# A change to a kernel

A Trainium2 kernel in raw Bass. Each change is traced through the code before it is run; then its result is given, and at the end why.

## The inputs

From the reference program:

~~~python
D_MODEL = 2048
BATCH = 1
SEQ = 256
DEPTH = 1
N_META = 16
RWKV_HEAD = 64
RWKV_HEADS = D_MODEL // RWKV_HEAD
RWKV_DIM = RWKV_HEADS * RWKV_HEAD
DECAY_LORA = 96
ICL_LORA = 96
GATE_LORA = 256
DECAY_SCALE = math.exp(-0.5)
GN_EPS = 64e-5
POOL_WINDOWS = (2, 4, 8, 16)
POOL_GROUPS = len(POOL_WINDOWS)
POOL_DIM = D_MODEL // 2
POOL_GROUP_DIM = POOL_DIM // POOL_GROUPS
N_BRANCHES = 2
RWKV_SPLITS = (RWKV_DIM, RWKV_DIM, RWKV_DIM, DECAY_LORA, ICL_LORA, GATE_LORA)
RWKV_COLS = sum(RWKV_SPLITS)
IN_COLS = RWKV_COLS + POOL_DIM + N_BRANCHES * D_MODEL
PEER_HEADS = 8
PEER_TOPK = 16
N_KEYS = 128
N_EXPERTS = N_KEYS * N_KEYS
PEER_KEY_DIM = 256
PEER_HALF = PEER_KEY_DIM // 2
PEER_BLOCK = 128
DN_ALPHA = (2.0 * DEPTH) ** 0.25
DN_BETA = (8.0 * DEPTH) ** -0.25
LN_EPS = 1e-5
kernel_name = 'hybrid_rwkv7_pool_peer_deepnorm'
_drawn_inputs = setup_inputs
def setup_inputs(seed: int = 0) -> dict:
    key = jax.random.key(seed)
    ks = iter(jax.random.split(key, 40))
    nrm = lambda shape, scale: jax.random.normal(next(ks), shape, jnp.float32) * scale
    uni = lambda shape, lo, hi: jax.random.uniform(next(ks), shape, jnp.float32, lo, hi)
    L, D = DEPTH, D_MODEL
    return {
        'x': nrm((BATCH, SEQ, D), 1.0),
        'meta_tokens': nrm((N_META, D), 1.0),
        'ln_in_g': 1.0 + nrm((D,), 0.05),
        'ln_in_b': nrm((D,), 0.05),
        'w_in': nrm((L, D, IN_COLS), D ** -0.5),
        'mu_shift': uni((L, RWKV_COLS), 0.0, 1.0),
        'w0': uni((L, RWKV_DIM), -4.0, 2.0),
        'w_w2': nrm((L, DECAY_LORA, RWKV_DIM), DECAY_LORA ** -0.5),
        'a0': nrm((L, RWKV_DIM), 0.5),
        'w_a2': nrm((L, ICL_LORA, RWKV_DIM), ICL_LORA ** -0.5),
        'w_g2': nrm((L, GATE_LORA, RWKV_DIM), GATE_LORA ** -0.5),
        'k_k': 0.85 + nrm((L, RWKV_DIM), 0.05),
        'k_a': 1.0 + nrm((L, RWKV_DIM), 0.05),
        'r_k': nrm((L, RWKV_HEADS, RWKV_HEAD), 0.1),
        'gn_g': 1.0 + nrm((L, RWKV_DIM), 0.05),
        'gn_b': nrm((L, RWKV_DIM), 0.05),
        'w_pool': nrm((L, POOL_GROUPS, POOL_GROUP_DIM, POOL_GROUP_DIM), POOL_GROUP_DIM ** -0.5),
        'pool_scale': 1.0 + nrm((L, POOL_DIM), 0.1),
        'b_gate': nrm((L, N_BRANCHES, D), 0.1),
        'w_branch_a': nrm((L, RWKV_DIM, D), RWKV_DIM ** -0.5),
        'w_branch_b': nrm((L, POOL_DIM, D), POOL_DIM ** -0.5),
        'w_out': nrm((L, D, D), DN_BETA * D ** -0.5),
        'ln1_g': 1.0 + nrm((L, D), 0.05),
        'ln1_b': nrm((L, D), 0.05),
        'w_q_peer': nrm((L, D, PEER_HEADS * PEER_KEY_DIM), D ** -0.5),
        'sub_keys': nrm((L, 2, N_KEYS, PEER_HALF), PEER_HALF ** -0.5),
        'u_table': nrm((L, N_EXPERTS, D), D ** -0.5),
        'v_table': nrm((L, N_EXPERTS, D), DN_BETA),
        'ln2_g': 1.0 + nrm((L, D), 0.05),
        'ln2_b': nrm((L, D), 0.05),
    }
def setup_inputs(seed=0):
    import zlib
    import numpy as np
    out = dict(_drawn_inputs(seed))
    spreads = {}
    factors = {}
    for name, (base, spread) in spreads.items():
        noise = np.random.default_rng([zlib.crc32(name.encode()), seed]).standard_normal(out[name].shape)
        drawn = base * np.exp(spread * noise) if base else spread * noise
        out[name] = __import__('jax').numpy.asarray(drawn.astype(out[name].dtype))
    for name, factor in factors.items():
        out[name] = (out[name] * factor).astype(out[name].dtype)
    return out
~~~

## The kernel

This version passes the check below. Parts that the changes do not touch are left out, as marked.

~~~python
import concourse.bass as bass
from concourse import mybir
from contextlib import ExitStack
import numpy as np
F32 = mybir.dt.float32
I32 = mybir.dt.int32
U32 = mybir.dt.uint32
F32R = mybir.dt.float32r
ALU = mybir.AluOpType
ACT = mybir.ActivationFunctionType
AX = mybir.AxisListType
P = 128
D = 2048
KT = D // P
META = 16
SEQ = 256
T = META + SEQ
TT = SEQ // P
HEAD = 64
PAIRS = D // P
CH = 64
NCH = 5
TP = NCH * CH
# ... lines 24 to 29 left out
LORA0 = 3 * D
POOL0 = LORA0 + DECAY_LORA + ICL_LORA + GATE_LORA
POOL_DIM = D // 2
# ... lines 33 to 35 left out
TOPK = 16
# ... lines 37 to 78 left out
def wait(eng, sem, value):
    if not isinstance(value, int) or value > 0:
        eng.wait_ge(sem, value)
def leading_bits(nc, high, x):
    return nc.vector.tensor_copy(high.bitcast(F32R), x)
def rest_bits(eng, low, x, high):
    return eng.tensor_tensor(low.bitcast(F32R), x, high, ALU.subtract)
def split(nc, high, low, x):
    leading_bits(nc, high, x)
    nc.vector.drain()
    return rest_bits(nc.vector, low, x, high)
def product(nc, out, wts, x, start, stop):
    (wh, wl), (xh, xl) = wts, x
    for n, (a, b) in enumerate(((wh, xh), (wh, xl), (wl, xh))):
        mm = nc.tensor.matmul(out, a.bitcast(F32R), b.bitcast(F32R), start=start and n == 0, stop=stop and n == 2)
    return mm
def input_stage(k, w):
    nc = k.nc
    with ExitStack() as ctx:
        xm = k.sb("x_meta", [META, D], ctx=ctx)
        gam = k.sb("ln_in_gamma", [P, D], ctx=ctx)
        bet = k.sb("ln_in_beta", [P, D], ctx=ctx)
        raw = k.sb("raw_vectors", [P, 2, P], ctx=ctx)
# ... lines 102 to 114 left out
        def _(sp):
# ... lines 116 to 118 left out
            sp.dma_start(gam[:], w["ln_in_g"].rearrange("(a d) -> a d", a=1).to_broadcast((P, D))).then_inc(s_gb, 16)
            sp.dma_start(bet[:], w["ln_in_b"].rearrange("(a d) -> a d", a=1).to_broadcast((P, D))).then_inc(s_gb, 16)
            sp.dma_start(k.const[:], w["consts"]).then_inc(s_const, 16)
            src = w["w_in"][0].rearrange("(k p) c -> p k c", p=P)
# ... lines 123 to 125 left out
        def _(pool):
            mu = w["mu_shift"][0, 0:3 * D].rearrange("(r c) -> r c", c=P)
            nc.gpsimd.memset(raw[:], 0.0).then_inc(s_zero, 1)
# ... lines 129 to 131 left out
            rows += [w["r_k"][0].rearrange("(r two) c -> r (two c)", two=2)]
# ... lines 133 to 135 left out
            for r in rows:
                done = 0
                while done < r.shape[0]:
                    n = min(r.shape[0] - done, P - at % P)
                    pool.dma_start(raw[at % P:at % P + n, at // P, :], r[done:done + n, :]).then_inc(s_raw, 16)
# ... lines 141 to 146 left out
        def _(dve):
            def rest_of_tile(i):
                _, n, t0 = (tiles[1:] + tiles[:1])[i]
                for q in range(4):
                    g = 4 * i + q + 1
                    dve.wait_ge(s_out, g)
                    rest_bits(nc.vector, k.hT[:, 4 * q:4 * q + 4, t0:t0 + n], tp[q][:, 0:4 * n].rearrange("p (k t) -> p k t", k=4),
# ... lines 154 to 187 left out
        def _(act):
# ... lines 189 to 192 left out
            for i, (_, n, t0) in enumerate(tiles[1:] + tiles[:1]):
                for q in range(4):
                    g += 1
                    act.wait_ge(s_turn, g)
                    nc.scalar.copy(k.hT_high[:, 4 * q:4 * q + 4, t0:t0 + n].bitcast(F32R),
                                   tp[(g - 1) % 4][:, 0:4 * n].rearrange("p (k t) -> p k t", k=4)).then_inc(s_out, 1)
        @block.tensor
        def _(pe):
            pe.wait_ge(s_const, 16)
            pe.wait_ge(s_raw, 16 * n_dma)
            nc.tensor.transpose(pv[:, 0:P], raw[:, 0, :], ident)
            nc.tensor.transpose(pv[:, P:2 * P], raw[:, 1, :], ident).then_inc(s_pv, 1)
            g = 0
            for i, (x, n, _) in enumerate(tiles[1:] + tiles[:1]):
                pe.wait_ge(s_h, i + 1)
                for q in range(4):
                    g += 1
                    if g > 4:
                        pe.wait_ge(s_rest, g - 4)
                    for j in range(4):
                        mm = nc.tensor.transpose(tp[(g - 1) % 4][:, j * n:(j + 1) * n],
                                                 x[:, (4 * q + j) * P:(4 * q + j + 1) * P], ident[0:n, 0:n])
                    mm.then_inc(s_turn, 1)
def lora_stage(k, w):
    nc = k.nc
    with ExitStack() as ctx:
        raw = k.lora_raw
        wh, wt = (k.sb(f"lora_weights{n}", [P, KT, POOL0 - LORA0], ctx=ctx) for n in ("_high", "_rest"))
        pp = [k.ps(f"lora_project{i}", [P, T], ctx) for i in range(len(k.lora_tiles))]
        s_w, s_split = k.s_lora_w, k.sem("lora_split")
        s_mm, s_own, s_mix = k.sem("lora_projected"), k.sem("lora_own"), k.sem("lora_mixed")
        block = ctx.enter_context(nc.Block())
        @block.tensor
        def _(pe):
            for g in range(4):
                pe.wait_ge(s_split, g + 1)
                for i, (c0, n) in enumerate(k.lora_tiles):
                    for kt in range(4 * g, 4 * g + 4):
                        mm = product(nc, pp[i][0:n, :], [x[:, kt, c0 - LORA0:c0 - LORA0 + n] for x in (wh, wt)],
                                     (k.hT_high[:, kt, :], k.hT[:, kt, :]), kt == 0, kt == KT - 1)
                    if g == 3:
                        mm.then_inc(s_mm, 1)
        @block.vector
        def _(dve):
            for g in range(4):
                dve.wait_ge(s_w[g], 16)
                split(nc, *(x[:, 4 * g:4 * g + 4, :] for x in (wh, wt, raw))).then_inc(s_split, 1)
            for i, (_, n) in enumerate(k.lora_tiles):
                dve.wait_ge(s_own, i + 1)
                nc.vector.scalar_tensor_tensor(out=k.lora[0:n, i, 1:T], in0=pp[i][0:n, 0:T - 1], scalar=k.mu_lora[0:n, i:i + 1],
                                               in1=k.lora[0:n, i, 1:T], op0=ALU.mult, op1=ALU.add).then_inc(s_mix, 1)
        @block.scalar
        def _(act):
            for i, (_, n) in enumerate(k.lora_tiles):
                act.wait_ge(s_mm, i + 1)
                nc.scalar.activation(k.lora[0:n, i, :], pp[i][0:n, :], ACT.Copy, scale=k.om_lora[0:n, i:i + 1]).then_inc(s_own, 1)
            for i, f in ((0, ACT.Tanh), (2, ACT.Sigmoid), (3, ACT.Sigmoid)):
                act.wait_ge(s_mix, i + 1)
# ... lines 251 to 266 stand in the diff
    nc = k.nc
    with ExitStack() as ctx:
        sb = lambda name, shape: k.sb(name, shape, ctx=ctx)
# ... lines 270 to 276 stand in the diff
        r, kx, v = two("r", [P, TP]), two("k", [P, TP]), two("v", [P, TP])
        sg, am, cs, csm = sb("decay_sigmoid", [P, TP]), sb("rate", [P, TP]), sb("decay_sum", [P, TP]), sb("decay_sum_prev", [P, TP])
        pe_, pi, pm = sb("decay_prod", [P, TP]), sb("decay_prod_inv", [P, TP]), sb("decay_prod_prev", [P, TP])
        kn, sq, rn = sb("k_for_norm", [P, TP]), sb("k_square", [P, TP]), sb("k_rnorm", [P, TP])
        k2, t1, rk = sb("k_mixed", [P, TP]), sb("k_scale", [P, TP]), sb("r_k_prod", [P, TP])
        gate, bon = three("gate", [P, SEQ]), three("bonus", [P, SEQ])
        ast, rst = two("A_st", [P, NCH, CH]), two("R_st", [P, NCH, CH])
        bst, kst, vst = (sb(n, [P, NCH, CH]) for n in ("B_st", "K_st", "V_st"))
        ends = two("chunk_decay", [P, NCH])
        lt, xs, zs = (sb(n, [P, NCH, CH]) for n in ("LT_st", "X_st", "Z_st"))
        mt, ys = two("MT_st", [P, NCH, CH]), two("Y_st", [P, NCH, CH])
        rbt, rkt, tok = two("RBT_st", [P, 4, CH]), two("RKT_st", [P, 4, CH]), two("BKV_by_token", [P, 3 * NCH - 2, CH])
        rhs, u, spc, s = sb("rhs", [P, CH]), sb("U", [P, CH]), sb("S_decayed", [P, CH]), two("S", [P, CH])
        yc, ysq, rstd = sb("y", [P, SEQ]), sb("y_square", [P, SEQ]), sb("y_rstd", [P, SEQ])
        pr = [k.ps(f"project{i}", [P, 512], ctx) for i in range(2)]
        low = k.ps("low_rank", [P, 512], ctx)
# ... lines 293 to 299 stand in the diff
                 "done", "zero", "rst")
        q = {n: k.sem(f"r_{n}") for n in names}
        n_zero = 9
        ones = k.const[:, C_ONES:C_ONES + P]
        turn = k.const[:, C_IST:C_IST + CH]
        heads = (slice(0, HEAD), slice(HEAD, P))
        real = slice(PAD, TP)
        rhs_ps, u_ps, mean_ps, var_ps = ch[0][:, 0:CH], ch[0][:, CH:2 * CH], ch[0][:, 256:512], ch[0][:, 0:256]
        s_ps, y_ps = ch[1][:, 0:CH], ch[1][:, P:P + SEQ]
        def mask(c0, n):
            return k.const[:, c0:c0 + CH].rearrange("p (c t) -> p c t", c=1).to_broadcast((P, n, CH))
        def by_head(out, wts, x, start=True, stop=True):
            for h in heads:
                mm = nc.tensor.matmul(out[h], wts[h], x[h], start=start, stop=stop)
            return mm
        def by_token(par, n, c):
            return tok[par][:, n * (NCH - 1) + c, :]
# ... lines 317 to 323 stand in the diff
                        units[name](i, p, p % 2)
        W = w["w_in"][0].rearrange("(k p) c -> p k c", p=P)
        Wg = w["w_g2"][0].rearrange("(j p) c -> p j c", p=P)
        block = ctx.enter_context(nc.Block())
        @block.sync
# ... lines 329 to 336 stand in the diff
                    sp.dma_start(dst, src).then_inc(q["lora_w"], 16)
        @block.gpsimd
        def _(pool):
            for t in (*r, *kx, *v, sg, am):
                nc.gpsimd.memset(t[:, 0:PAD], 0.0).then_inc(q["zero"], 1)
            nc.gpsimd.memset(eps[:], GN_EPS).then_inc(q["zero"], 1)
        @block.tensor
        def _(pe):
            at = [0]
            def f(n, b, par):
                for _ in range(n):
                    i, kt = divmod(at[0], KT)
                    u, kh = divmod(at[0], HK)
                    if kt == 0:
                        wait(pe, q["shifted"], b * 3 + i - 1)
                    if kh == 0:
                        wait(pe, q["split"], b * 6 + u + 1)
                    mm = product(nc, pr[(3 * par + i) % 2][:, 0:T], (wh[u % 3][:, kh, :], wt[u % 3][:, kh, :]),
                                 (k.hT_high[:, kt, :], k.hT[:, kt, :]), kt == 0, kt == KT - 1)
                    if kh == HK - 1:
                        mm.then_inc(q["project"], 1)
                    at[0] = (at[0] + 1) % (3 * KT)
            def lw(_, p, par):
                wait(pe, q["lora_w"], p * 48 + 48)
                wait(pe, q["tok"], p * 2)
                wait(pe, q["bonr"], p)
                nc.tensor.matmul(low[:, 0:T], ww2[:], k.lora[0:DECAY_LORA, 0, :], start=True, stop=True).then_inc(q["lora_mm"], 1)
            def la(_, p, par):
                wait(pe, q["sig"], p * 3 + 1)
                nc.tensor.matmul(low[:, 0:T], wa2[:], k.lora[0:ICL_LORA, 1, :], start=True, stop=True).then_inc(q["lora_mm"], 1)
            def lg(_, p, par):
                wait(pe, q["sig"], p * 3 + 2)
                for j in range(2):
                    mm = nc.tensor.matmul(low[:, 0:SEQ], wg2[:, j, :], k.lora[:, 2 + j, META:T], start=(j == 0), stop=(j == 1))
                mm.then_inc(q["lora_mm"], 1)
            def nm(_, p, par):
                wait(pe, q["sig"], p * 3 + 3)
                wait(pe, q["ksq"], p + 1)
                nc.tensor.matmul(low[:, 0:TP], ones, sq[:], start=True, stop=True).then_inc(q["norm"], 1)
            def bo(_, p, par):
                wait(pe, q["nroot"], p + 1)
                wait(pe, q["rk"], p + 1)
                nc.tensor.matmul(low[:, 0:SEQ], ones, rk[:, CH:TP], start=True, stop=True).then_inc(q["bonus"], 1)
            def gr(_, p, par):
                wait(pe, q["st"], p + 1)
                wait(pe, q["kst"], p + 1)
                wait(pe, q["Y"], p * LEVELS)
                for n, lhs, rh in ((0, bst, ast[par]), (1, ast[par], bst), (2, kst, ast[par])):
                    for c in range(NCH):
                        mm = by_head(inv[n][:, c * CH:(c + 1) * CH], lhs[:, c, :], rh[:, c, :])
                    mm.then_inc(q["gram"], 1)
            def rb(_, p, par):
                wait(pe, q["rst"], p + 1)
# ... lines 390 to 393 left out
            def rk_(_, p, par):
# ... lines 395 to 408 left out
            def Z(i, p, par):
# ... lines 410 to 416 left out
                mm.then_inc(q["Z"], 1)
            def W_(i, p, par):
                wait(pe, q["Zst"], p * 5 + i)
                wait(pe, q["Y"], p * LEVELS + i)
                if i == 1:
                    wait(pe, q["rbr"], p * 2 + 2)
                    wait(pe, q["mtr"], p + 1)
                if i < LEVELS - 1:
                    for c in chunks(i):
                        mm = by_head(inv[2][:, c * CH:(c + 1) * CH], ys[par][:, c, :], zs[:, c, :])
                    mm.then_inc(q["W"], 1)
                for c in chunks(i):
                    mm = by_head(inv[1][:, c * CH:(c + 1) * CH], zs[:, c, :], ys[par][:, c, :])
                mm.then_inc(q["WT"], 1)
            def r_(c, p, par):
                if c == 0:
                    wait(pe, q["Y"], p * LEVELS + LEVELS)
                    wait(pe, q["tok"], p * 2 + 2)
                    wait(pe, q["vsqrt"], p)
                mm = by_head(rhs_ps, mt[par][:, c, :], by_token(par, 2, c), stop=(c == 0))
                if c:
                    wait(pe, q["S"], p * 4 + c)
                    mm = by_head(rhs_ps, ast[par][:, c, :], s[c % 2], start=False)
                mm.then_inc(q["rhs"], 1)
                if c > 1:
                    output(c - 1, par)
            def output(c, par):
                y = y_ps[:, (c - 1) * CH:c * CH]
                by_head(y, s[c % 2], rst[par][:, c, :], stop=False)
                by_head(y, by_token(par, 2, c), rkt[par][:, c - 1, :], start=False, stop=False)
                by_head(y, u, rbt[par][:, c - 1, :], start=False).then_inc(q["Yo"], 1)
            def u_(c, p, par):
                wait(pe, q["rhsc"], p * 5 + c + 1)
                by_head(u_ps, ys[par][:, c, :], rhs).then_inc(q["U"], 1)
            def s_(c, p, par):
                wait(pe, q["Uc"], p * 5 + c + 1)
                if c < NCH - 1:
                    if c == 0:
                        wait(pe, q["Yc"], p)
                    by_head(s_ps, by_token(par, 1, c), by_token(par, 2, c), stop=False)
                    by_head(s_ps, by_token(par, 0, c), u, start=False).then_inc(q["Snew"], 1)
                else:
                    output(c, par)
            def gm(_, p, par):
                wait(pe, q["Yc"], p + 1)
                nc.tensor.matmul(mean_ps, ones, yc[:], start=True, stop=True).then_inc(q["mean"], 1)
            def gv(_, p, par):
                wait(pe, q["sqr"], p + 1)
                nc.tensor.matmul(var_ps, ones, ysq[:], start=True, stop=True).then_inc(q["var"], 1)
            schedule({"f": f, "lw": lw, "la": la, "lg": lg, "nm": nm, "bo": bo, "gr": gr, "rb": rb, "rk": rk_, "t": t,
                      "Z": Z, "W": W_, "r": r_, "u": u_, "s": s_, "gm": gm, "gv": gv})
        @block.scalar
# ... lines 469 to 476 stand in the diff
                if i == 0:
                    wait(act, q["rm"], p + 1)
                    wait(act, q["st"], p - 1)
                    wait(act, q["rst"], p - 1)
                wait(act, q["project"], p * 6 + 2 * i + 2)
                nc.scalar.activation(t[:, real], pr[(3 * par + i) % 2][:, 0:T], ACT.Copy, scale=cur[par][:, o:o + 1]).then_inc(q["own"], 1)
            def kn_(_, p, par):
                wait(act, q["shifted"], p * 3 + 3)
                wait(act, q["st"], p)
                nc.scalar.activation(kn[:], kx[par][:], ACT.Copy, scale=cur[par][:, V_KK:V_KK + 1])
                wait(act, q["norm"], p)
                nc.scalar.activation(sq[:], kx[par][:], ACT.Square, scale=cur[par][:, V_KK:V_KK + 1]).then_inc(q["ksq"], 1)
            def lw(_, p, par):
                wait(act, q["csum"], p)
                wait(act, q["lora_mm"], p * 3 + 1)
                nc.scalar.activation(sg[:, real], low[:, 0:T], ACT.Tanh, scale=0.5, bias=cur[par][:, V_W0H:V_W0H + 1]).then_inc(q["sig"], 1)
            def la(_, p, par):
                wait(act, q["st"], p)
                wait(act, q["lora_mm"], p * 3 + 2)
                nc.scalar.activation(am[:, real], low[:, 0:T], ACT.Tanh, scale=0.5, bias=cur[par][:, V_A0H:V_A0H + 1]).then_inc(q["sig"], 1)
            def lg(_, p, par):
                wait(act, q["done"], p - 2)
                wait(act, q["lora_mm"], p * 3 + 3)
                nc.scalar.copy(gate[p % 3][:], low[:, 0:SEQ]).then_inc(q["sig"], 1)
            def ex(_, p, par):
                wait(act, q["endc"], p)
                wait(act, q["rst"], p)
                wait(act, q["csum"], p + 1)
                nc.scalar.activation(pe_[:], cs[:], ACT.Exp, scale=-DECAY)
                nc.scalar.activation(pi[:], cs[:], ACT.Exp, scale=DECAY)
                nc.scalar.activation(pm[:], csm[:], ACT.Exp, scale=-DECAY).then_inc(q["exps"], 1)
            def nm(_, p, par):
                wait(act, q["st"], p)
                wait(act, q["norm"], p + 1)
                nc.scalar.activation(rn[:], low[:, 0:TP], ACT.Sqrt).then_inc(q["nroot"], 1)
            def ab(_, p, par):
                wait(act, q["shifted"], p * 3 + 3)
                wait(act, q["tok"], p * 2)
                nc.scalar.copy(vst[:], c3(v[par][:])).then_inc(q["vst"], 1)
            def t(j, p, par):
                wait(act, q["tok_mm"], p * 2 + j + 1)
                n = min(8, 3 * NCH - 2 - 8 * j) * CH
                dst = tok[par][:].rearrange("p a b -> p (a b)")[:, 8 * j * CH:8 * j * CH + n]
                nc.scalar.copy(dst, low[:, 0:n]).then_inc(q["tok"], 1)
            def r_(c, p, par):
                wait(act, q["rhs"], p * 5 + c + 1)
                nc.scalar.copy(rhs[:], rhs_ps).then_inc(q["rhsc"], 1)
            def u_(c, p, par):
                wait(act, q["U"], p * 5 + c + 1)
                nc.scalar.copy(u[:], u_ps).then_inc(q["Uc"], 1)
            def y(_, p, par):
                wait(act, q["done"], p)
                wait(act, q["Yo"], p * 4 + 4)
                nc.scalar.copy(yc[:], y_ps).then_inc(q["Yc"], 1)
            def gm(_, p, par):
                wait(act, q["center"], p + 1)
                nc.scalar.activation(ysq[:], yc[:], ACT.Square).then_inc(q["sqr"], 1)
            def gv(_, p, par):
                wait(act, q["done"], p)
# ... lines 536 to 549 stand in the diff
            def e(i, p, par):
                m = (V_MUR, V_MUK, V_MUV)[i]
                t = (r, kx, v)[i][par][:, PAD + 1:]
                wait(dve, q["own"], p * 3 + i + 1)
                n.scalar_tensor_tensor(out=t, in0=pr[(3 * par + i) % 2][:, 0:T - 1], scalar=cur[par][:, m:m + 1], in1=t,
                                       op0=ALU.mult, op1=ALU.add).then_inc(q["shifted"], 1)
            def la(_, p, par):
                wait(dve, q["sig"], p * 3 + 1)
                n.tensor_scalar(sg[:, real], sg[:, real], 0.5, 0.5, ALU.mult, ALU.add)
                d()
                n.tensor_tensor_scan(cs[:], k.const[:, C_SCAN:C_SCAN + TP], sg[:], 0.0, ALU.mult, ALU.add)
                wait(dve, q["sig"], p * 3 + 2)
                n.tensor_scalar(t1[:], am[:], cur[par][:, V_KAH:V_KAH + 1], cur[par][:, V_KAC:V_KAC + 1], ALU.mult, ALU.add)
                d()
                n.tensor_tensor(csm[:], cs[:], sg[:], ALU.subtract).then_inc(q["csum"], 1)
                n.tensor_tensor(k2[:], kx[par][:], t1[:], ALU.mult)
                d()
                n.scalar_tensor_tensor(out=rk[:], in0=r[par][:], scalar=cur[par][:, V_RK:V_RK + 1], in1=k2[:],
                                       op0=ALU.mult, op1=ALU.mult).then_inc(q["rk"], 1)
            def nm(_, p, par):
                wait(dve, q["nroot"], p + 1)
                n.tensor_scalar(rn[:], rn[:], 1e-12, None, ALU.max)
                d()
                n.reciprocal(rn[:], rn[:])
            def bo(_, p, par):
                wait(dve, q["bonus"], p + 1)
                n.tensor_tensor(bon[p % 3][:], low[:, 0:SEQ], v[par][:, CH:TP], ALU.mult).then_inc(q["bonr"], 1)
# ... lines 577 to 582 stand in the diff
                d()
                n.scalar_tensor_tensor(out=k2[:], in0=am[:], scalar=1.0, in1=kn[:], op0=ALU.add, op1=ALU.mult)
                n.tensor_tensor(ast[par][:], c3(kn[:]), c3(pm[:]), ALU.mult)
                d()
                n.scalar_tensor_tensor(out=bst[:], in0=c3(k2[:]), scalar=-0.5, in1=c3(pi[:]), op0=ALU.mult, op1=ALU.mult).then_inc(q["st"], 1)
            def gr(_, p, par):
                n.tensor_copy(ends[par][:], pe_[:, CH - 1::CH]).then_inc(q["endc"], 1)
                wait(dve, q["gram"], p * 3 + 1)
                n.tensor_tensor(lt[:], c3(inv[0][:, 0:TP]), mask(C_SU, NCH), ALU.mult).then_inc(q["maskT"], 1)
                wait(dve, q["gram"], p * 3 + 2)
                n.tensor_tensor(xs[:], c3(inv[1][:, 0:TP]), mask(C_M1, NCH), ALU.mult).then_inc(q["lread"], 1)
                d()
                n.tensor_tensor(ys[par][:], lt[:], mask(C_LEV, NCH), ALU.mult)
                n.tensor_tensor(xs[:], xs[:], mask(C_IST, NCH), ALU.add).then_inc(q["X"], 1)
                d()
                n.tensor_tensor(ys[par][:], ys[par][:], mask(C_IST, NCH), ALU.add).then_inc(q["Y"], 1)
            def rb(_, p, par):
                wait(dve, q["gram2"], p * 2 + 1)
                n.tensor_tensor(rbt[par][:], c3(inv[0][:, 0:SEQ]), mask(C_IU, 4), ALU.mult).then_inc(q["rbr"], 1)
            def rk_(_, p, par):
                wait(dve, q["gram2"], p * 2 + 2)
                n.tensor_tensor(rkt[par][:], c3(inv[1][:, 0:SEQ]), mask(C_IU, 4), ALU.mult).then_inc(q["rbr"], 1)
                n.tensor_tensor(mt[par][:], c3(inv[2][:, 0:TP]), mask(C_SU, NCH), ALU.mult).then_inc(q["mtr"], 1)
            def Z(i, p, par):
                wait(dve, q["Z"], p * 5 + i)
                c0 = chunks(i).start
                n.tensor_tensor(zs[:, c0:], c3(inv[0][:, c0 * CH:TP]), mask(C_LEV + CH * i, NCH - c0), ALU.mult).then_inc(q["Zst"], 1)
            def W_(i, p, par):
                c0 = chunks(i).start
                add = slice(c0 * CH, TP)
                if i < LEVELS - 1:
                    wait(dve, q["W"], p * 4 + i)
                    n.tensor_tensor(xs[:, c0:], xs[:, c0:], c3(inv[2][:, add]), ALU.add).then_inc(q["X"], 1)
                wait(dve, q["WT"], p * 5 + i)
                n.tensor_tensor(ys[par][:, c0:], ys[par][:, c0:], c3(inv[1][:, add]), ALU.add).then_inc(q["Y"], 1)
            def r_(c, p, par):
                if 0 < c < NCH - 1:
                    n.tensor_scalar(spc[:], s[c % 2][:], ends[par][:, c:c + 1], None, ALU.mult)
            def s_(c, p, par):
                if c < NCH - 1:
                    d()
                    wait(dve, q["Snew"], p * 4 + c + 1)
                    end, new = ends[par][:, c:c + 1], s[(c + 1) % 2][:]
                    if c:
                        ins = n.scalar_tensor_tensor(out=new, in0=s_ps, scalar=end, in1=spc[:], op0=ALU.mult, op1=ALU.add)
                    else:
                        ins = n.tensor_scalar(new, s_ps, end, None, ALU.mult)
                    ins.then_inc(q["S"], 1)
                    d()
            def gm(_, p, par):
                n.tensor_copy(gcur[:], k.vec[:, V_GNG:V_GNB + 1, p])
                wait(dve, q["mean"], p + 1)
                n.scalar_tensor_tensor(out=yc[:], in0=mean_ps, scalar=-1.0 / HEAD, in1=yc[:], op0=ALU.mult, op1=ALU.add).then_inc(q["center"], 1)
            def ge(_, p, par):
                wait(dve, q["vsqrt"], p + 1)
                n.reciprocal(rstd[:], rstd[:])
                d()
                n.scalar_tensor_tensor(out=yc[:], in0=yc[:], scalar=gcur[:, 0:1], in1=rstd[:], op0=ALU.mult, op1=ALU.mult)
                d()
                n.scalar_tensor_tensor(out=yc[:], in0=yc[:], scalar=gcur[:, 1:2], in1=bon[p % 3][:], op0=ALU.add, op1=ALU.add)
                d()
# ... lines 644 to 650 stand in the diff
        nc.vector.bn_stats(stats[0:n, j, :], x[:, 512 * j:512 * (j + 1)])
    return norm_variance(nc, n, stats, mv, rs)
def norm_variance(nc, n, stats, mv, rs):
    nc.vector.drain()
    nc.vector.bn_aggr(mv[0:n, :], stats[0:n, :, :])
    nc.vector.drain()
    nc.vector.tensor_scalar(rs[0:n, 0:1], mv[0:n, 1:2], LN_EPS, None, ALU.add)
    nc.vector.drain()
    return nc.vector.reciprocal(rs[0:n, 1:2], rs[0:n, 0:1])
def norm_apply(nc, x, n, mv, rs, gamma, beta):
    y, t = rs[0:n, 2:3], rs[0:n, 3:4]
    nc.vector.drain()
    nc.vector.tensor_scalar(t, y, y, rs[0:n, 0:1], ALU.mult, ALU.mult)
    nc.vector.drain()
    nc.vector.tensor_scalar(t, t, -0.5, 1.5, ALU.mult, ALU.add)
    nc.vector.drain()
    nc.vector.tensor_tensor(y, y, t, ALU.mult)
    nc.vector.drain()
    nc.vector.tensor_scalar(x, x, mv[0:n, 0:1], y, ALU.subtract, ALU.mult)
    nc.vector.drain()
    nc.vector.tensor_tensor(x, x, gamma[0:n, :], ALU.mult)
    nc.vector.drain()
    return nc.vector.tensor_tensor(x, x, beta[0:n, :], ALU.add)
def row_broadcast(v):
    return v.rearrange("(a d) -> a d", a=1).to_broadcast((P, D))
def pool_stage(k, w):
    nc = k.nc
    groups, gd = len(POOL_WINDOWS), POOL_DIM // len(POOL_WINDOWS)
    gt = gd // P
    with ExitStack() as ctx:
        HK = KT // 2
        raw = k.sb("pool_weights", [P, KT, gd], ctx=ctx)
        wh, wt = ([k.sb(f"pool_weights{n}{i}", [P, KT, gd], ctx=ctx) for i in range(2)] for n in ("_high", "_rest"))
        wm = k.sb("pool_mix", [P, groups, gt, gd], ctx=ctx)
        uu = k.sb("pool_in", [P, 2, gt, T], ctx=ctx)
        sm = k.sb("pool_sums", [P, 2, gt, T], ctx=ctx)
        pd = k.sb("pooled", [P, 2, gt, SEQ], ctx=ctx)
        pu = [[k.ps(f"pool_u{i}{j}", [P, 512], ctx) for j in range(gt)] for i in range(2)]
        pm = [[k.ps(f"pool_m{i}{j}", [P, 512], ctx) for j in range(gt)] for i in range(2)]
        s_w, s_wm = [k.sem("pool_w0"), k.sem("pool_w1")], k.sem("pool_wm")
        s_split, s_rest = k.sem("pool_split"), k.sem("pool_rest")
        s_u, s_uc, s_pd, s_m, s_y = k.sem("pool_u"), k.sem("pool_uc"), k.sem("pool_d"), k.sem("pool_m"), k.sem("pool_y")
        src = w["w_in"][0].rearrange("(k p) c -> p k c", p=P)
        block = ctx.enter_context(nc.Block())
        @block.sync
        def _(sp):
            for g in range(groups):
                for h in range(2):
                    wait(sp, s_split, 2 * (g - 1) + h + 1)
                    sp.dma_start(raw[:, h * HK:(h + 1) * HK], src[:, h * HK:(h + 1) * HK, POOL0 + g * gd:POOL0 + (g + 1) * gd]).then_inc(s_w[h], 16)
                if g == 0:
                    for h in range(groups):
                        sp.dma_start(wm[:, h, :, :], w["w_pool"][0, h].rearrange("(j p) d -> p j d", p=P)).then_inc(s_wm, 16)
        @block.tensor
        def _(pe):
# ... lines 706 to 713 left out
            for g in range(groups):
                wait(pe, s_uc, gt * (g - 1))
                for j in range(gt):
                    for kt in range(KT):
                        if j == 0 and kt % HK == 0:
                            wait(pe, s_split, 2 * g + kt // HK + 1)
                        mm = product(nc, pu[g % 2][j][:, 0:T], [x[g % 2][:, kt, j * P:(j + 1) * P] for x in (wh, wt)],
# ... lines 721 to 728 left out
        def _(dve):
            def parts(g):
                wait(dve, s_u, gt * (g - 1))
                for h in range(2):
                    dve.wait_ge(s_w[h], 16 * g + 16)
                    split(nc, *(x[:, h * HK:(h + 1) * HK] for x in (wh[g % 2], wt[g % 2], raw))).then_inc(s_split, 1)
# ... lines 735 to 763 left out
        def _(act):
# ... lines 765 to 770 left out
            for g in range(groups):
                wait(act, s_pd, g - 1)
                for j in range(gt):
                    act.wait_ge(s_u, gt * g + j + 1)
                    nc.scalar.copy(uu[:, g % 2, j, :], pu[g % 2][j][:, 0:T]).then_inc(s_uc, 1)
# ... lines 776 to 778 left out
def merge_stage(k, w):
    nc = k.nc
    with ExitStack() as ctx:
        HK = KT // 2
        halves = [(n, h) for n, kts in enumerate((KT, KT, KT, KT // 2)) for h in range(kts // HK)]
        raw, wh, wt = ([k.sb(f"merge_w{n}{i}", [P, HK, P], ctx=ctx) for i in range(2)] for n in ("", "_high", "_rest"))
# ... lines 785 to 793 left out
        W = w["w_in"][0].rearrange("(k p) c -> p k c", p=P)
# ... lines 795 to 799 left out
        def _(sp):
            def load(m, first=False):
                col = 0 if first else sp.snap(m * (2 * P))
                for i in range(2):
                    for u, (n, h) in enumerate(halves):
# ... lines 805 to 809 left out
                        src, c0 = ((W, GATE0), (W, GATE0 + D), (A, 0), (B, 0))[n]
                        sp.dma_start(raw[at % 2][:], src[:, h * HK:(h + 1) * HK, bass.ds(col + (c0 + i * P), P)]).then_inc(s_w[at % 2], 16)
# ... lines 812 to 817 left out
        def _(pe):
            def step(m, first=False):
                for i in range(2):
                    if not first:
                        wait(pe, s_done[i], m)
                    for u, (n, h) in enumerate(halves):
# ... lines 824 to 828 left out
                        for kh in range(HK):
                            kt = h * HK + kh
                            mm = product(nc, ps[i][n][:, 0:SEQ], [x[(7 * i + u) % 2][:, kh, :] for x in (wh, wt)],
                                         [x[:, kt, :] for x in xs[n]], kt == 0, last and kh == HK - 1)
# ... lines 833 to 848 left out
        def _(dve):
            def parts(m, i, us, first=False):
                for u in us:
# ... lines 852 to 855 left out
                    split(nc, wh[at % 2][:], wt[at % 2][:], raw[at % 2][:]).then_inc(s_split, 1)
# ... lines 857 to 864 left out
            def keep(m, i):
# ... lines 866 to 871 left out
                rest_bits(nc.vector, k.mT[:, at, :].rearrange("p a t -> p (a t)"), g[:, 0, :], g[:, 1, :]).then_inc(s_done[i], 1)
# ... lines 873 to 888 left out
            split(nc, ya_high[:], ya_rest[:], k.yaT[:]).then_inc(s_y, 1)
# ... lines 890 to 894 left out
def out_stage(k, w):
    nc = k.nc
    NB = D // 512
    with ExitStack() as ctx:
        QK = KT // 4
        raw = k.out_raw
        wh, wt = ([k.sb(f"out_w{n}{i}", [P, QK, 512], ctx=ctx) for i in range(2)] for n in ("_high", "_rest"))
        gam, bet = (k.sb(f"ln1_{n}", [P, D], ctx=ctx)[:, :] for n in ("gamma", "beta"))
# ... lines 903 to 910 left out
        W = w["w_out"][0].rearrange("(k p) c -> p k c", p=P)
# ... lines 912 to 914 left out
        def _(sp):
            for n in range(NB):
                for q4 in range(4):
# ... lines 918 to 920 left out
                    sp.dma_start(raw[q4 % 2][:], W[:, q4 * QK:(q4 + 1) * QK, n * 512:(n + 1) * 512]).then_inc(s_w[q4 % 2], 16)
# ... lines 922 to 927 left out
        def _(pe):
            def step(m, first=False):
                for i in range(2):
                    if not first:
                        wait(pe, s_ev[i], m * TT)
                    for q4 in range(4):
                        wait(pe, s_split, m * 8 + 4 * i + q4 + 1)
                        for t in range(TT):
                            for kh in range(QK):
                                kt = q4 * QK + kh
                                mm = product(nc, ps[i][t][:], [x[:, kt, t * P:(t + 1) * P] for x in (k.mT_high, k.mT)],
                                             (wh[q4 % 2][:, kh, :], wt[q4 % 2][:, kh, :]), kt == 0, kt == KT - 1)
# ... lines 940 to 955 left out
        def _(dve):
            def parts(n, quarters):
                for q4 in quarters:
# ... lines 959 to 963 left out
                    split(nc, wh[q4 % 2][:], wt[q4 % 2][:], raw[q4 % 2][:]).then_inc(s_split, 1)
# ... lines 965 to 984 left out
        def _(act):
# ... lines 986 to 988 left out
            for t in range(TT):
                for q4 in range(4):
                    act.wait_ge(s_tp, t * 4 + q4 + 1)
                    nc.scalar.copy(k.h1T[:, 4 * q4:4 * q4 + 4, t * P:(t + 1) * P], tp[q4][:].rearrange("p (j t) -> p j t", t=P)).then_inc(s_tc, 1)
def route_peer_stage(k, w, out):
# ... lines 994 to 1002 left out
    with ExitStack() as ctx:
        sb = lambda name, shape, dt=F32: k.sb(name, shape, dt, ctx=ctx)
        wt = [k.query_raw, [sb(f"query_w1{i}", [P, KT, P]) for i in range(2)]]
# ... lines 1006 to 1014 left out
        ef, ex = sb("expert_sides", [P, 2, TT, TOPK]), sb("expert_f", [P, TT, TOPK])
        gsum, grec = sb("gate_sum", [P, HEADS, TT]), sb("gate_rsum", [P, HEADS, TT])
        ur = [sb(f"up_rows{i}", [P, D]) for i in range(RU)]
        vr = [sb(f"down_rows{i}", [P, D]) for i in range(RV)]
# ... lines 1019 to 1021 left out
        gam, bet = sb("ln2_gamma", [P, D]), sb("ln2_beta", [P, D])
        y = sb("ln2_y", [P, D])
# ... lines 1024 to 1036 left out
        W = w["w_q_peer"][0].rearrange("(k p) c -> p k c", p=P)
# ... lines 1038 to 1048 left out
        def _(sp):
            sp.dma_start(keys[:], w["sub_keys"][0].rearrange("s k c -> k s c")).then_inc(s_key_in, 16)
            for h in range(1, HEADS):
                for i in range(2):
# ... lines 1053 to 1055 left out
                    sp.dma_start(wt[h % 2][i][:], W[:, :, col:col + P]).then_inc(s_wq[h % 2][i], 16)
# ... lines 1057 to 1084 left out
        def _(pe):
# ... lines 1086 to 1089 left out
            def query(h, part, parts):
                for m in range(2 * KT * part // parts, 2 * KT * (part + 1) // parts):
# ... lines 1092 to 1096 left out
                    mm = nc.tensor.matmul(pq[i][:, 0:SEQ], wt[h % 2][i][:, kt, :], k.h1T[:, kt, :], start=(kt == 0), stop=(kt == KT - 1))
# ... lines 1098 to 1139 left out
        def _(act):
            act.wait_ge(s_key_turn, 1)
            nc.scalar.copy(kT[:], pt[:, 0:2 * P].rearrange("p (s c) -> p s c", s=2)).then_inc(s_key, 1)
            def query(h):
                for i in range(2):
# ... lines 1145 to 1147 left out
                    nc.scalar.copy(qT[i][:], pq[i][:, 0:SEQ]).then_inc(s_q, 1)
            def score(h):
                for i in range(2):
# ... lines 1151 to 1153 left out
                    nc.scalar.copy(sc[:, :, i, :], pk[i][:, 0:TT * P].rearrange("p (t k) -> p t k", t=TT)).then_inc(s_s, 1)
            def exps(h):
# ... lines 1156 to 1168 left out
            exps(0)
# ... lines 1170 to 1172 left out
            for u in range(UNITS):
                g, r = divmod(u, PER_HEAD)
                if r == 2 and g + 1 < HEADS:
                    exps(g + 1)
# ... lines 1177 to 1191 left out
        def _(dve):
# ... lines 1193 to 1208 left out
            def route(h):
# ... lines 1210 to 1238 left out
                v.scalar_tensor_tensor(out=ex[:], in0=ef[:, 0], scalar=float(N_KEYS), in1=ef[:, 1], op0=ALU.mult, op1=ALU.add)
                d()
                v.tensor_copy(k.idx[:, :, h, :], ex[:]).then_inc(s_idx, 1)
# ... lines 1242 to 1300 left out
def program(nc, w, out):
    ctx = ExitStack()
    with ctx:
# ... lines 1304 to 1307 left out
        k.h = k.sb("h", [P, TT, D])
        k.vec = k.sb("vectors", [P, NVEC, PAIRS])
# ... lines 1310 to 1314 left out
        with ExitStack() as front:
# ... lines 1316 to 1319 left out
            with ExitStack() as early:
                k.lora_raw = k.sb("lora_weights", [P, KT, POOL0 - LORA0], ctx=early)
                k.s_lora_w = [k.sem(f"lora_w{g}") for g in range(4)]
# ... lines 1323 to 1340 left out
_INS = ["x", "meta_tokens", "ln_in_g", "ln_in_b", "w_in", "mu_shift", "w0", "w_w2", "a0", "w_a2", "w_g2", "k_k", "k_a", "r_k",
        "gn_g", "gn_b", "w_pool", "pool_scale", "b_gate", "w_branch_a", "w_branch_b", "w_out", "ln1_g", "ln1_b", "w_q_peer",
        "sub_keys", "u_table", "v_table", "ln2_g", "ln2_b"]
def kernel(**inputs):
# ... lines 1345 to 1352 left out
    out = nc.dram_tensor("out", (1, SEQ, D), F32, kind="ExternalOutput").ap()
# ... lines 1354 to 1356 left out
~~~

## The check

Each version is built for the chip and then run in the instruction-level simulator with its race detector on. The run must end, and the outputs must be finite and agree with the reference within bounds. A version can fail by a data race, a semaphore race, a deadlock, NaN or inf, wrong values, a read of memory that it has not written, or a refusal by the build. The simulator fills memory that was never written with NaN and refuses most reads of bytes that still belong to an earlier tile.

## Change 1, to the kernel above

~~~diff
--- before.py
+++ after.py
@@ -251,16 +251,16 @@
                 n = k.lora_tiles[i][1]
                 nc.scalar.activation(k.lora[0:n, i, :], k.lora[0:n, i, :], f)
 ORDER = (
-    ("sp", 0), ("cv", 0), ("gr", 0), ("r", 0), ("t", 0), ("f", 6),
-    ("sp", 1), ("u", 0), ("rb", 0), ("s", 0), ("rk", 0), ("t", 1), ("kn", 0), ("f", 6),
-    ("sp", 2), ("r", 1), ("Z", 1), ("u", 1), ("lw", 0), ("f", 6), ("e", 0),
-    ("s", 1), ("W", 1), ("r", 2), ("Z", 2), ("u", 2), ("la", 0), ("f", 6),
-    ("sp", 3), ("s", 2), ("W", 2), ("r", 3), ("Z", 3), ("u", 3), ("lg", 0), ("f", 6),
+    ("sp", 1), ("cv", 0), ("gr", 0), ("r", 0), ("t", 0), ("sp", 2), ("f", 6),
+    ("u", 0), ("rb", 0), ("s", 0), ("rk", 0), ("t", 1), ("kn", 0), ("f", 6),
+    ("r", 1), ("Z", 1), ("u", 1), ("lw", 0), ("sp", 3), ("f", 6), ("e", 0),
+    ("s", 1), ("W", 1), ("r", 2), ("Z", 2), ("u", 2), ("la", 0), ("sp", 4), ("f", 6),
+    ("s", 2), ("W", 2), ("r", 3), ("Z", 3), ("u", 3), ("lg", 0), ("sp", 5), ("f", 6),
     ("ex", 0), ("s", 3), ("W", 3), ("r", 4), ("Z", 4), ("u", 4), ("nm", 0), ("f", 6), ("e", 1),
-    ("sp", 4), ("s", 4), ("W", 4), ("Z", 5), ("bo", 0), ("yc", 0), ("f", 4),
-    ("ab", 0), ("sp", 5), ("W", 5), ("gm", 0), ("f", 4), ("gv", 0), ("f", 4), ("ge", 0), ("e", 2),
+    ("s", 4), ("W", 4), ("Z", 5), ("bo", 0), ("yc", 0), ("ahead", 0), ("f", 4),
+    ("ab", 0), ("W", 5), ("gm", 0), ("f", 4), ("gv", 0), ("f", 4), ("ge", 0), ("e", 2),
 )
-STAGE = {"sp": 0, "cv": 0, "f": 0, "e": 0, "kn": 1, "lw": 1, "la": 1, "lg": 1, "ex": 1, "nm": 1, "bo": 1, "ab": 1,
+STAGE = {"ahead": -1, "sp": 0, "cv": 0, "f": 0, "e": 0, "kn": 1, "lw": 1, "la": 1, "lg": 1, "ex": 1, "nm": 1, "bo": 1, "ab": 1,
          "gr": 2, "rb": 2, "rk": 2, "Z": 2, "W": 2, "t": 2,
          "r": 3, "u": 3, "s": 3, "yc": 3, "gm": 3, "gv": 3, "ge": 3}
 def rwkv_stage(k, w):
@@ -270,7 +270,7 @@
         two = lambda name, shape: [sb(f"{name}{i}", shape) for i in range(2)]
         three = lambda name, shape: [sb(f"{name}{i}", shape) for i in range(3)]
         HK = KT // 2
-        raw = two("w_in", [P, HK, P])
+        raw = three("w_in", [P, HK, P])
         wh, wt = three("w_in_high", [P, HK, P]), three("w_in_rest", [P, HK, P])
         ww2, wa2, wg2 = sb("w_decay2", [DECAY_LORA, P]), sb("w_rate2", [ICL_LORA, P]), sb("w_gate2", [P, 2, P])
         cur, gcur, eps = two("pair_vectors", [P, NVEC]), sb("pair_norm_vectors", [P, 2]), sb("group_norm_eps", [P, 1])
@@ -293,7 +293,7 @@
         inv = [k.ps(f"invert{i}", [P, 512], ctx) for i in range(3)]
         ch = [k.ps(f"chain{i}", [P, 512], ctx) for i in range(2)]
         c3 = lambda t, n=CH: t.rearrange("p (c t) -> p c t", t=n)
-        names = ("w_in0", "w_in1", "high", "split", "lora_w", "project", "own", "shifted", "rm", "lora_mm", "sig", "csum", "exps",
+        names = ("w_in0", "w_in1", "w_in2", "high", "split", "lora_w", "project", "own", "shifted", "rm", "lora_mm", "sig", "csum", "exps",
                  "ksq", "norm", "nroot", "rk", "bonus", "bonr", "st", "kst", "vst", "endc", "gram",
                  "maskT", "lread", "mtr", "gram2", "rbr", "tok_mm", "tok", "X", "Y", "Z", "Zst", "WT", "W",
                  "rhs", "rhsc", "U", "Uc", "Snew", "S", "Yo", "Yc", "mean", "center", "sqr", "var", "vsqrt",
@@ -317,7 +317,7 @@
         def chunks(i):
             return range(1 if (1 << i) >= META else 0, NCH)
         def schedule(units):
-            for b in range(PAIRS + 3):
+            for b in range(-1, PAIRS + 3):
                 for name, i in ORDER:
                     p = b - STAGE[name]
                     if name in units and 0 <= p < PAIRS:
@@ -329,8 +329,8 @@
         def _(sp):
             for b in range(PAIRS):
                 for u in range(6):
-                    wait(sp, q["split"], b * 6 + u - 1)
-                    sp.dma_start(raw[u % 2][:], W[:, u % 2 * HK:u % 2 * HK + HK, b * P + u // 2 * D:b * P + u // 2 * D + P]).then_inc(q[f"w_in{u % 2}"], 16)
+                    wait(sp, q["split"], b * 6 + u - 2)
+                    sp.dma_start(raw[u % 3][:], W[:, u % 2 * HK:u % 2 * HK + HK, b * P + u // 2 * D:b * P + u // 2 * D + P]).then_inc(q[f"w_in{u % 3}"], 16)
                 wait(sp, q["lora_mm"], b * 3)
                 for dst, src in ((ww2[:], w["w_w2"][0][:, b * P:(b + 1) * P]), (wa2[:], w["w_a2"][0][:, b * P:(b + 1) * P]),
                                  (wg2[:], Wg[:, :, b * P:(b + 1) * P])):
@@ -469,8 +469,8 @@
         def _(act):
             def sp_(u, b, par):
                 wait(act, q["project"], b * 6 + u - 2)
-                wait(act, q[f"w_in{u % 2}"], b * 48 + 16 * (u // 2) + 16)
-                nc.scalar.copy(wh[u % 3][:].bitcast(F32R), raw[u % 2][:]).then_inc(q["high"], 1)
+                wait(act, q[f"w_in{u % 3}"], b * 32 + 16 * (u // 3) + 16)
+                nc.scalar.copy(wh[u % 3][:].bitcast(F32R), raw[u % 3][:]).then_inc(q["high"], 1)
             def e(i, p, par):
                 o = (V_OMR, V_OMK, V_OMV)[i]
                 t = (r, kx, v)[i][par]
@@ -536,14 +536,14 @@
                 wait(act, q["var"], p + 1)
                 nc.scalar.activation(rstd[:], var_ps, ACT.Sqrt, scale=1.0 / HEAD, bias=eps[:, 0:1]).then_inc(q["vsqrt"], 1)
             wait(act, q["zero"], n_zero)
-            schedule({"sp": sp_, "e": e, "kn": kn_, "lw": lw, "la": la, "lg": lg, "ex": ex, "nm": nm, "ab": ab, "t": t, "r": r_, "u": u_,
+            schedule({"ahead": sp_, "sp": sp_, "e": e, "kn": kn_, "lw": lw, "la": la, "lg": lg, "ex": ex, "nm": nm, "ab": ab, "t": t, "r": r_, "u": u_,
                       "yc": y, "gm": gm, "gv": gv})
         @block.vector
         def _(dve):
             d, n = nc.vector.drain, nc.vector
             def sp_(u, b, par):
                 wait(dve, q["high"], b * 6 + u + 1)
-                rest_bits(nc.vector, wt[u % 3][:], raw[u % 2][:], wh[u % 3][:]).then_inc(q["split"], 1)
+                rest_bits(nc.vector, wt[u % 3][:], raw[u % 3][:], wh[u % 3][:]).then_inc(q["split"], 1)
             def cv(_, p, par):
                 d()
                 n.tensor_copy(cur[par][:], k.vec[:, :, p]).then_inc(q["rm"], 1)
@@ -577,6 +577,7 @@
             def ab(_, p, par):
                 wait(dve, q["exps"], p + 1)
                 n.tensor_tensor(kst[:], c3(k2[:]), c3(pi[:]), ALU.mult).then_inc(q["kst"], 1)
+                d()
                 n.tensor_tensor(kn[:], kn[:], rn[:], ALU.mult)
                 wait(dve, q["Yo"], (p - 1) * 4)
                 n.tensor_tensor(rst[par][:], c3(r[par][:]), c3(pe_[:]), ALU.mult).then_inc(q["rst"], 1)
@@ -644,7 +645,7 @@
                 wait(dve, q["sig"], p * 3 + 3)
                 n.tensor_tensor(k.yaT[:, p, :], yc[:], gate[p % 3][:], ALU.mult).then_inc(q["done"], 1)
             wait(dve, q["zero"], n_zero)
-            schedule({"sp": sp_, "cv": cv, "e": e, "la": la, "nm": nm, "bo": bo, "ab": ab, "gr": gr, "rb": rb, "rk": rk_,
+            schedule({"ahead": sp_, "sp": sp_, "cv": cv, "e": e, "la": la, "nm": nm, "bo": bo, "ab": ab, "gr": gr, "rb": rb, "rk": rk_,
                       "Z": Z, "W": W_, "r": r_, "s": s_, "gm": gm, "ge": ge})
 def norm_stats(nc, x, n, stats, mv, rs):
     for j in range(4):
~~~

### Trace

1. Hunks in order.
 - `ORDER`/`STAGE`: moves the six `sp` units, adds `("ahead", 0)` with stage -1.
 - `raw`: two slots to three, `[P, 8, 128]` each, 4096 B more per partition.
 - `names`: adds `w_in2`.
 - `schedule`: loop starts at b = -1.
 - SP: wait becomes `split` >= 6b+u-2; slot and semaphore become u % 3.
 - ACT `sp_`: `w_in{u % 3}` at 32b+16(u//3)+16. DVE `sp_`: reads `raw[u % 3]`. Both dictionaries map `ahead` to `sp_`.
 - DVE `ab`: adds `d()` before `kn*rn`.

2. Is every unit run exactly once, in order? At b=-1 all stages >= 0 give p < 0; only `ahead` gives p=0, so ACT and DVE run unit 0 of pair 0. At b=0 they run units 1, 2, 3, 4, 5, then unit 0 of pair 1. At b=15 `ahead` gives p=16, rejected by `p < PAIRS`. The sequence is g = 6b+u without gap, 96 units. PE has no `ahead` entry and its `f` counts are 6·6+4·3 = 48 = 3·KT.

3. Can a DMA overwrite `raw` too early? Load g writes slot g%3, previously held by g-3. `split` >= g-2 means units 0..g-3 are split. The DVE split itself waits `high` >= g+1 of its unit, so the ACT read is finished as well. For b=0, u=0..2 the value is <= 0, which `wait` skips on fresh slots. u=3 waits 1. Both readers are covered.

4. Are the load semaphore values right? Slot 0 gets u=0 and u=3 per pair: 16 and 32 for b=0, 48 and 64 for b=1. The formula gives 16, 32, 48, 64. At b=15, u=5 on `w_in2`: 480+16+16 = 512 = 32 loads. The DMA page warns that two DMAs in flight may fill one count; here load g is issued only after unit g-3 was consumed, so each semaphore has one load in flight. That condition closes it.

5. `wh[u % 3]`: ACT waits `project` >= g-2, so the products of g-3 are complete, and they had waited for their split, so the DVE read of `wh` is over. `wt[u % 3]` is written after `high` g+1, hence after the same wait. No overlap.

6. Could the new order deadlock against PE? Cumulative `f` counts by row are 6, 12, 18, 24, 30, 36, 40, 44, 48, with 8 per unit.
 - sp1 and sp2 wait `project` 6b-1 and 6b: previous iteration's work.
 - sp3 (row 3) waits 6b+1: count 8, inside row 2.
 - sp4 (row 4) waits 6b+2: count 16, row 3. sp5 (row 5) waits 6b+3: count 24, row 4.
 - `ahead` (row 7) waits 6b+4: count 32, row 6.
 Seen from PE, row 1 needs unit 0 (ahead), row 2 unit 1, row 3 unit 2 (from 16), row 5 unit 3 (24), row 6 unit 4 (32), row 8 unit 5 (40). Each is issued before that `f`.

7. SP sits in `wait(sp, q["lora_mm"], b * 3)` before the next pair's loads. Does `ahead` in iteration b starve? It needs load 0 of pair b+1, hence `lora_mm` 3b, which is PE `lg` of pair b-1 in row 5 of iteration b. That needs `sig` 3p+2 from ACT `la` in row 4. Both precede row 7 on their own engines. For b=0 the value is 0. The load also wants `split` 6b+4, units 0..3, done by row 3. No cycle. The `lora_w` values for pair b-1 are issued in the preceding iteration, before row 3 needs them.

8. DVE now blocks in sp2, sp3, sp4 after ACT `t`, `lw`, `la`. Do these need later DVE work? `lw` waits `csum` p and `lora_mm`, whose PE side waits `tok` 2p and `bonr` p, both earlier. `la` waits `st` p, from an earlier `ab`. DVE `la` waits `sig` 3p+1 and 3p+2, before ACT sp4. ACT `t` waits `tok_mm`; the body of PE `t` is left out, but the old order also had DVE enter its unit 1 only after ACT `t` 0. `yc` precedes ACT `ahead` and waits `Yo` 4p+4, produced by PE `s` 4 from `Uc`, with no DVE `ahead` involved.

9. The old sp0 stood before `cv`. Does `cur[par]` lose its guard against ACT readers of pair b-2? DVE sp1 now precedes `cv` and waits `high` 6b+2. ACT issues that copy after all `scale=cur`/`bias=cur` reads of iteration b-1, and its queue is strict FIFO with completion-attached increments. The new wait still stands after those reads, and DVE's own reads are behind the `d()` in `cv`.

10. The Vector page warns that DRAIN timing is no visibility fence between DVE instructions. With sp waits moved, are DVE read-after-writes still separated?
 - `rn`: reciprocal in `nm` (row 6), read in `ab` (row 8). Between them come `e`, W4, Z5, `bo`, `ahead`, and the new `d()` closes it directly.
 - `xs`/`ys`: gr→W1, `s_` drains. W1→W2 and W2→W3, drains of s2 and s3. W3→W4, the `d()` inside `nm`. W4→W5, the drains in `ab`.
 - `s`, `spc`: `s_` opens and ends with `d()`. `cur` copy is followed by `gr`'s drains before `e`.
 - `k2` from `la` to `kst`: drains in s2, s3, `nm`. `gcur`: `d()` after the reciprocal in `ge`.
 Nothing depended solely on a moved wait.

11. Cross-engine reuse. `kst`/`bst` are rewritten in `ab` after `exps` p+1, which ACT posts after both `t` copies had `tok_mm`. `ast[par]` is behind `Yo` 4(p-1). `cs`/`csm` rewrites follow `ab`'s `exps` wait. `pr` banks keep `shifted` 3b+i-1: i=0 needs the e1 of the previous pair, i=1 its e2, i=2 needs e0 from row 3, while its first product is in row 6. None of these waits moved.

12. Space and operands. The printed rwkv tiles, new slot included, add to about 102,400 B plus pair vectors; the printed pool stage tiles alone sum to 16384+65536+8192+4352+4352+4096 = 102,912 B. The persistent allocations are partly left out, so the exact total cannot be formed, but nothing shows the growth crossing the limit. One more semaphore is small against the 256 on the core, of which some are reserved. `rest_bits` operands all start at partition 0, so the quadrant hazard does not arise.

13. Weighing. The riskiest new access is the unit-0 prefetch into `raw[0]` and `wh[0]` across the pair boundary. It is closed by `wait(sp, q["split"], b * 6 + u - 2)` and `wait(act, q["project"], b * 6 + u - 2)`. The remaining doubt is in left-out lines of PE `t` and total space. The forecast is that this version passes.

Verdict before the run: it passes the check (chance of passing: 92 in 100).

### Result

The version passed the check. It also gave the right result on a Trainium2 chip.

## Why change 1 passed

A near version failed with a data race:

~~~text
RaceCondition: Single-core race (core 0)
READ(k_rnorm) without proper synchronization with prior op WRITE(k_rnorm) which is DVE instruction #88, but this READ is only synchronized with DVE instructions through #87.
Prior Instruction I-10049 : DVE Reciprocal out=[dt.float32@k_rnorm_set:[[320, 128], [1, 320]]] in=[dt.float32@k_rnorm_set:[[320, 128], [1, 320]]] 
Current Instruction I-10058 : DVE TensorTensor out=[dt.float32@k_for_norm_set:[[320, 128], [1, 320]]] in=[dt.float32@k_for_norm_set:[[320, 128], [1, 320]], dt.float32@k_rnorm_set:[[320, 128], [1, 320]]] op=AluOpType.mult 
~~~

From that version to this one:

~~~diff
--- before.py
+++ after.py
@@ -578,4 +578,5 @@
                 wait(dve, q["exps"], p + 1)
                 n.tensor_tensor(kst[:], c3(k2[:]), c3(pi[:]), ALU.mult).then_inc(q["kst"], 1)
+                d()
                 n.tensor_tensor(kn[:], kn[:], rn[:], ALU.mult)
                 wait(dve, q["Yo"], (p - 1) * 4)
~~~

The place most easily broken is `rn` on the Vector engine. `nm` ends with `n.reciprocal(rn[:], rn[:])`, which carries no increment, and `ab` reads `rn` in `n.tensor_tensor(kn[:], kn[:], rn[:], ALU.mult)`. The added `d()` stands between them. Without it the near version's run reports exactly this pair: I-10049, the Reciprocal, against I-10058, synchronised only "through #87".

The passing kernel had no drain there either. For pair 0, the one reported, its protection was indirect: `("sp", 4)` stood after `("nm", 0)`. PE's `f` of the row ending in `("e", 1)` covers counts 30 to 35, so at count 32 it waited for `split` 6b+5, an increment by a DVE instruction issued after the reciprocal. PE `bo` followed, and DVE `bo` waited `bonus`, which closed the loop back to DVE. The new order puts `("sp", 4)` before `nm`, so that `split` value no longer covers the reciprocal, and `ahead` increments a value that PE awaits only in the next iteration.

The rule, from the Trainium skill's Vector engine page, is that program order and the automatic flush do not make a same-engine read-after-write safe. That an explicit `d()` satisfies the detector is shown by the two runs.

The trace in hindsight. Step 10 decided it, naming the pair and the new `d()` between its two instructions.

False in step 10: "Nothing depended solely on a moved wait". For pair 0, `rn` had depended on the old place of `("sp", 4)`, through `split`, PE and `bonus`.

Also false in step 10: "`cur` copy is followed by `gr`'s drains before `e`". At b=0 and b=1 `gr` gets p = -2 and -1 and is skipped; there `rm` and `own`, through ACT `e`, order the copy before DVE `e`.

Incomplete in the same way in step 10 is the line on `xs`/`ys`. At b=2 `s_` gets p = -1 and is skipped, and at b=17 `nm` and `ab` get p = 16 and are skipped, so the drains it names are absent there. What orders these accesses for every pair is the chain through PE: its `W_` waits `Y` p*LEVELS+i, and DVE `W_` waits `WT` before it touches `ys` and, for i up to 4, `W` before it touches `xs`.

Step 13 ranked the prefetch as riskiest, while the near run points to `rn`. Step 8 rested partly on the left-out body of PE `t`, and step 12 on unprinted allocations; the pass settles both doubts.

To carry over. When units move in an interleaved schedule, trace for each unsignalled Vector write the full chain through the other engines that ordered its later Vector read, and check that it still starts after the write or that an explicit drain replaces it.
